# A change to a kernel

A Trainium2 kernel in Tile. Each change is traced through the code before it is run; then its result is given, and at the end why.

## The inputs

From the reference program:

~~~python
D_MODEL = 1024
BATCH = 1
SEQ = 1024
DEPTH = 1
CHUNK = 64
SUB = 16
N_SUB = CHUNK // SUB
EPS = 1e-6
A_HEADS = 8
A_DK = 128
A_KEY = A_HEADS * A_DK
A_DV = D_MODEL // A_HEADS
B_HEADS = 4
B_KEY = D_MODEL // 2
B_DK = B_KEY // B_HEADS
B_DV = D_MODEL // B_HEADS
B_RANK = 16
B_GATE_NORM = 16.0
C_HEADS = 8
C_DK = 128
C_KEY = C_HEADS * C_DK
C_DV = D_MODEL // C_HEADS
C_CONV = 4
C_QKV = 2 * C_KEY + D_MODEL
D_FF = 4 * D_MODEL
N_BRANCH = 3
SPLITS = (A_KEY, A_KEY, D_MODEL, D_MODEL,
          B_KEY, B_KEY, D_MODEL, B_RANK, D_MODEL,
          C_QKV, C_HEADS, C_HEADS, D_MODEL,
          N_BRANCH * D_MODEL)
N_IN = 2 * A_KEY + 2 * D_MODEL + 2 * B_KEY + 2 * D_MODEL + B_RANK + C_QKV + 2 * C_HEADS + D_MODEL + N_BRANCH * D_MODEL
_first_inputs = first_inputs
_narrow_inputs = first_inputs
D_MIX = D_MODEL
HEAD_DIM = 64
A_WIDTH = 3 * D_MIX // 8
A_HEADS_2 = A_WIDTH // HEAD_DIM
A_BLOCK = 128
B_WIDTH = 3 * D_MIX // 8
B_HEADS_2 = B_WIDTH // HEAD_DIM
def setup_inputs(seed=0):
    out = dict(first_inputs(seed))
    for name, value in second_inputs(seed + 1).items():
        if name != "x":
            out[name + "_2"] = value
    return out
def setup_inputs(seed=0):
    import zlib
    import numpy as np
    out = dict(_drawn_inputs(seed))
    spreads = {}
    factors = {'norm_mix_g_2': 8.0,
     'a_v_norm_g_2': 8.0,
     'a_spatial_w_2': 2.679,
     'a_spatial_b_2': 8.0,
     'b_conv_b_2': 8.0,
     'b_rg_w_2': 8.0,
     'b_rg_b_2': 64.0,
     'b_ig_w_2': 7.202,
     'b_ig_b_2': 64.0,
     'b_lambda_2': 4.785,
     'c_a_re_2': 64.0,
     'c_a_im_2': 39.048,
     'c_log_dt_2': 6.667,
     'c_b_re_2': 58.112,
     'c_b_im_2': 59.992,
     'c_c_re_2': 57.696,
     'c_c_im_2': 60.248,
     'c_glu_w_2': 7.092,
     'c_glu_b_2': 8.0,
     'mix_out_norm_g_2': 8.0,
     'norm_ffn_g_2': 8.0,
     'router_group_w_2': 4.708,
     'router_group_b_2': 8.0,
     'router_expert_w_2': 5.799,
     'router_expert_b_2': 64.0,
     'expert_w_gate_2': 4.708,
     'expert_w_up_2': 4.353,
     'expert_w_down_2': 4.366,
     'final_norm_g_2': 8.364}
    for name, (base, spread) in spreads.items():
        noise = np.random.default_rng([zlib.crc32(name.encode()), seed]).standard_normal(out[name].shape)
        drawn = base * np.exp(spread * noise) if base else spread * noise
        out[name] = jnp.asarray(drawn.astype(out[name].dtype))
    for name, factor in factors.items():
        out[name] = (out[name] * factor).astype(out[name].dtype)
    return out
~~~

## The kernel

This version passes the check below. Parts that the changes do not touch are left out, as marked.

~~~python
import math
from contextlib import ExitStack
import concourse.bass as bass
import concourse.tile as tile
from concourse import mybir
from concourse._compat import with_exitstack
import concourse._compat as _compat
def _quiet(msg, *args, **kwargs):
    pass
_compat.warn_once_per_call_stack = _quiet
_compat.log.warn_once_per_call_stack = _quiet
F32 = mybir.dt.float32
# ... lines 13 to 16 left out
OP = mybir.AluOpType
AX = mybir.AxisListType
PSUM = bass.MemoryType.PSUM
DRAM = bass.MemoryType.DRAM
POOL = mybir.EngineType.Pool
PE = mybir.EngineType.PE
T = 1024
D = 1024
NT = 8
EPS = 1e-6
PASSES = ((0, 0), (0, 1), (1, 0))
def bcast_rows(ap, n, parts=128):
    return bass.AP(tensor=ap.tensor, offset=ap.offset, ap=[[0, parts], [1, n]])
class Kern:
# ... lines 31 to 37 stand in the diff
        s.clk = 0.0
        s.cst = ctx.enter_context(tc.tile_pool(name="cst", bufs=1))
        s.dr = ctx.enter_context(tc.tile_pool(name="dr", bufs=1, space=DRAM))
        s.pp = ctx.enter_context(tc.tile_pool(name="pp", bufs=1, space=PSUM))
        s.consts()
    def emit(s, name, ap, view=None):
        if name in s.dbg:
            d = s.dbg[name]
            s.nc.sync.dma_start(view(d) if view else d, ap)
    def pool(s, name, side=None):
        return s.tc.tile_pool(name=name, bufs=1, side=side, reuse_waits="tile")
    def mm(s, out, a, b, start=True, stop=True, **kw):
        n, m = math.prod(b.shape[1:]), math.prod(a.shape[1:])
        s.clk += (max(n, 2 * m) if b.dtype == F32R else 4 * max(n, m)) / 2400.0
        return s.nc.tensor.matmul(out, a, b, start=start, stop=stop, **kw)
# ... lines 53 to 56 left out
        return s.pp.tile([128, 512], F32, name="pd", tag="pd", bufs=4)
    def psl(s):
        return s.pp.tile([128, 512], F32, name="pl", tag="pl", bufs=2)
    def pss(s):
        return s.pp.tile([128, 512], F32, name="ps", tag="ps", bufs=1)
    def pst(s):
        return s.pp.tile([128, 512], F32, name="pt", tag="pt", bufs=1)
    def consts(s):
        nc, cst = s.nc, s.cst
        with s.pool("cw") as w:
# ... lines 67 to 78 left out
            s.ident = cst.tile([128, 128], F32, name="ident")
            nc.vector.tensor_scalar(s.ident, dff, 0.0, None, op0=OP.is_equal)
            s.ge = cst.tile([128, 128], F32, name="ge")
            nc.vector.tensor_scalar(s.ge, dff, 0.0, None, op0=OP.is_ge)
            s.mneg = cst.tile([128, 128], F32, name="mneg")
            nc.vector.tensor_scalar(s.mneg, s.ge, 1.0, 1e30, op0=OP.subtract, op1=OP.mult)
            s.ones = cst.tile([128, 128], F32, name="ones")
            nc.vector.memset(s.ones, 1.0)
            s.gt = gt = cst.tile([128, 128], F32, name="gt")
            nc.vector.tensor_scalar(gt, dff, 0.0, None, op0=OP.is_gt)
            s.lev = {}
            for h in (1, 2, 4, 8, 16):
                a = w.tile([128, 128], F32, name="lva", bufs=2)
                nc.vector.scalar_tensor_tensor(a, xf, float(h), gt, op0=OP.is_ge, op1=OP.mult)
# ... lines 93 to 100 stand in the diff
        nc.gpsimd.tensor_tensor(out, out, s.mhalf[:, :n], op=OP.pow)
    def split(s, dst, src, n):
        s.nc.scalar.copy(dst[:, 0], src)
        s.nc.vector.tensor_sub(dst[:, 1], src, dst[:, 0].bitcast(F32))
    def piece(s, parts, k, at=None):
        raw = s.wp.tile([128, 512], F32, name="wr", tag="wr", bufs=2)
        off = 0
        for ap in parts:
            n = ap.shape[2]
            s.nc.sync.dma_start(raw.rearrange("p (k n) -> p k n", k=k)[:, :, off:off + n], ap)
# ... lines 111 to 115 left out
            w = wp.tile([128, 2, 512], F32R, name="wh", tag=tag, bufs=bufs)
        else:
            w = at
        rv = raw.rearrange("p (k n) -> p k n", k=k)[:, :, :off]
# ... lines 120 to 131 left out
    def g_dense_ch(s, hT, W, evac, ths=(0, 1), ns=(0, 1)):
        acc = {}
        for kp in range(4):
            for n in ns:
                for th in ths:
# ... lines 137 to 139 left out
                    for k in range(2):
                        for i, (a, b) in enumerate(PASSES):
                            s.mm(ps, W[kp][:, a, k, n * 128:(n + 1) * 128], hT[th][:, b, 2 * kp + k, :],
# ... lines 143 to 149 left out
    def g_dense_tok(s, hT, W, evac, tps=range(4)):
        acc = {}
        for kp in range(4):
            for tp in tps:
# ... lines 154 to 156 left out
                for j in range(2):
                    t = 2 * tp + j
                    for k in range(2):
                        for i, (a, b) in enumerate(PASSES):
                            s.mm(ps[:, j * 256:(j + 1) * 256],
# ... lines 162 to 176 left out
    def drive(s, blocks, queues):
        cur, state = None, [None] * len(queues)
        while True:
            best, moved = None, False
            for n, q in enumerate(queues):
                if state[n] is None:
                    if not q:
                        continue
                    state[n] = [q.pop(0), s.clk, None]
                st = state[n]
                if st[2] is not None:
                    if not st[2]():
                        continue
                    st[1:] = [max(st[1], s.clk), None]
                if st[1] > s.clk:
                    best = st[1] if best is None else min(best, st[1])
                    continue
                w = next(st[0], False)
                if w is False:
                    state[n] = None
                else:
                    st[1:] = [s.clk, w] if callable(w) else [s.clk + w, None]
                moved = True
                break
            if moved:
                continue
            if cur is None:
                for i, (ok, fn) in enumerate(blocks[:s.AHEAD]):
                    if ok is None or ok():
                        cur = fn()
                        blocks.pop(i)
                        break
            if cur is not None:
                if next(cur, False) is False:
                    cur = None
            elif best is not None:
                s.idle = getattr(s, "idle", 0) + best - s.clk
                s.clk = best
            else:
                assert not blocks and not any(state), "stuck"
                return
    def to_T(s, src, dst, t4):
        nc = s.nc
        for g in range(2):
            pt = s.psl()
# ... lines 222 to 229 left out
    def phase0(s, hT):
        nc, A = s.nc, s.A
# ... lines 232 to 234 left out
        def norm(t):
            xt = s.wc.tile([128, D], F32, name="xt", tag="wc", bufs=3)
            nc.sync.dma_start(xt, x[t])
            h = s.wc.tile([128, D], F32, name="h0", tag="ic", bufs=4)
# ... lines 239 to 252 left out
    def phase1(s):
        nc, tc, A = s.nc, s.tc, s.A
        O = s.OFF
        w_in = A["w_in"][0]
        yT_d = s.dr.tile([D, T], F32, name="yT_d")
        with ExitStack() as es:
            hp = es.enter_context(s.pool("hT1"))
            hT = [hp.tile([128, 2, 8, 512], F32R, name=f"hT{i}") for i in range(2)]
            s.wc = es.enter_context(s.pool("wc"))
            wk = es.enter_context(s.pool("wk"))
            s.wk = wk
            s.nb_d = s.dr.tile([32, 1024], F32, name="nb_d")
            s.yb_d = s.dr.tile([32, 1024], F32, name="yb_d")
            s.Y = s.wc.tile([128, 8, 128], F32, name="Y")
            nc.gpsimd.memset(s.Y, 0.0)
            s.x = s.phase0(hT)
            for t in range(4):
                next(s.x)
            s.params1()
            with tc.manual_schedule(engines={PE}):
                s.units(hT, w_in, yT_d)
        return yT_d
    def units(s, hT, w_in, yT_d):
# ... lines 276 to 282 stand in the diff
            return lambda: free[tag] >= n
        def flush(j):
            if {("A", 2 * j), ("A", 2 * j + 1), ("B", j), ("C", 2 * j), ("C", 2 * j + 1)} <= flag:
                QF.append(s.flush_y(j, yT_d))
        def gate(key, tag, off_g, off_m, onorm):
            def fn():
                free[tag] -= 1
                G = yield from s.gates(hT, w_in, off_g, off_m, onorm, tag, 2 if tag == "G" else 1)
                flag.add(key)
                s.Gs[key] = G
# ... lines 293 to 296 left out
        blocks = []
        def first():
            free["ic"] -= 2
            free["ia"] -= 3
            P = P0
            W1 = s.wcols(w_in, (O["c_q"], 128), (O["c_k"], 128),
                         at=(V0[:, 0], V0[:, 1], (s.wk, "wa", 2), (s.wk, "wa", 2)))
            W2 = s.wcols(w_in, (O["a_q"], 128), (O["a_f"], 128), at=(None, None, None, (s.wk, "G", 2)))
            outs, ev1 = s.conv_block((0, 8))
            qkf, ev2 = s.branch_a(0)
            n = 0
            for W, ev in ((W1, ev1), (W2, ev2)):
                for _ in s.g_dense_ch(hT, W, ev, ths=(0,)):
                    n += 1
# ... lines 311 to 317 stand in the diff
            yield from s.g_dense_ch(hT, W2, ev2, ths=(1,))
            QA.append(s.gla(qkf, ("A", 0), 0, 0, 128, 0, 0.5, True, flush))
        blocks.append((None, first))
        for j in range(4):
            for hh in range(2):
                h = 2 * j + hh
                P = dict(h=h, j=j, hh=hh) if h else P0
                def cqk(P=P, h=h):
                    free["ic"] -= 2
                    W = s.wcols(w_in, (O["c_q"] + h * 128, 128), (O["c_k"] + h * 128, 128))
# ... lines 328 to 330 left out
                    QC.append(s.chain_c(P, flush))
                def cv(P=P, h=h):
                    free["ic"] -= 1
                    W = s.wcols(w_in, (O["c_v"] + h * 128, 128))
# ... lines 335 to 337 left out
                    flag.add(("cv", h))
                def aqf(h=h, j=j, hh=hh):
                    free["ia"] -= 3
                    W = s.wcols(w_in, (O["a_q"] + h * 128, 128), (O["a_f"] + h * 128, 128))
                    qkf, ev = s.branch_a(h)
                    yield from s.g_dense_ch(hT, W, ev)
                    QA.append(s.gla(qkf, ("A", h), j, hh * 128, 128, hh * 128, 0.5, True, flush))
                def v(j=j, off=O["a_i"], key="VA"):
                    free["V"] -= 1
                    s.V = yield from s.v_block(hT, w_in, off + j * 256)
                    flag.add((key, j))
                if h:
                    blocks.append((ready("ic", 2), cqk))
                blocks.append((ready("ic", 1), cv))
                if hh == 0:
                    blocks.append((ready("V", 1), v))
                if h:
                    blocks.append((ready("ia", 3), aqf))
                blocks += [gate(("GA", h), "G", O["a_g"] + h * 128, O["m"] + h * 128, on["hgrn_onorm"]),
                           gate(("GC", h), "Gc", O["c_g"] + h * 128, O["m"] + 2048 + h * 128,
                                on["gdn_onorm"])]
            def bqk(j=j):
# ... lines 360 to 372 stand in the diff
        wk = s.wk
        lg = wk.tile([128, 8], F32, name="lg")
        nc.scalar.dma_start(lg, A["hgrn_lb_logits"][0].rearrange("(h p) -> p h", p=128))
        e = wk.tile([128, 8], F32, name="lbe")
        nc.vector.tensor_sub(e, lg, lg)
        nc.scalar.activation(e, e, AF.Exp)
        r = wk.tile([128, 8], F32, name="lbr")
# ... lines 380 to 384 left out
        s.lb_half = cst.tile([128, 8], F32, name="lb_half")
        nc.vector.tensor_scalar(s.lb_half, lb, -0.5, 0.5, op0=OP.mult, op1=OP.add)
        s.lb_nhalf = cst.tile([128, 8], F32, name="lb_nhalf")
        nc.vector.tensor_scalar(s.lb_nhalf, lb, 0.5, -0.5, op0=OP.mult, op1=OP.add)
        s.lb_off = cst.tile([128, 8], F32, name="lb_off")
        nc.vector.tensor_add(s.lb_off, s.lb_half, lb)
        s.on = {}
        for n, w in (("hgrn_onorm", 128), ("gla_onorm", 256), ("gdn_onorm", 128)):
            t = cst.tile([128, w], F32, name=n)
            nc.scalar.dma_start(t, bcast_rows(A[n], w))
            s.on[n] = t
        s.gkb = cst.tile([128, 4], F32, name="gkb")
        nc.scalar.dma_start(s.gkb, A["gla_b_gk"][0].rearrange("(h p) -> p h", p=128))
# ... lines 398 to 404 stand in the diff
        v = w_in.rearrange("(k p) n -> p k n", p=128)
        nc.scalar.dma_start(raw[:, :, 0:16], v[:, :, O["b_gk"]:O["b_gk"] + 16])
# ... lines 407 to 413 stand in the diff
                for i, (a, b) in enumerate(PASSES):
                    s.mm(ps[:32], ws[:, a, k * 32:(k + 1) * 32], hT[th][:, b, k, :],
# ... lines 416 to 440 stand in the diff
                                s.ident[:32, :32])
        ab = wk.tile([128, 2, 8, 8], F32, name="cab")
        pv = pt[:, :256].rearrange("p (c n) -> p c n", c=8)
        for i in range(2):
            nc.vector.tensor_copy(ab[:, i].rearrange("p h c -> p c h"), pv[:, :, 16 + 8 * i:24 + 8 * i])
        dtb = wk.tile([128, 2, 8], F32, name="dtb")
        nc.scalar.dma_start(dtb[:, 0], bcast_rows(A["gdn_dt_bias"], 8))
        nc.scalar.dma_start(dtb[:, 1], bcast_rows(A["gdn_a_log"], 8))
        ea = wk.tile([128, 8], F32, name="ea")
        nc.scalar.activation(ea, dtb[:, 1], AF.Exp)
        xa = wk.tile([128, 8, 8], F32, name="xa")
        nc.vector.tensor_add(xa, ab[:, 0], dtb[:, 0, :, None].to_broadcast([128, 8, 8]))
        u = wk.tile([128, 8, 8], F32, name="xu")
        nc.scalar.activation(u, xa, AF.Abs)
        nc.scalar.activation(u, u, AF.Exp, scale=-1.0)
        nc.scalar.activation(u, u, AF.Ln, bias=1.0)
        nc.vector.scalar_tensor_tensor(u, xa, 0.0, u, op0=OP.max, op1=OP.add)
        la = xa.rearrange("p h c -> p (h c)")
        nc.vector.scalar_tensor_tensor(la.rearrange("p (h c) -> p h c", h=8), u, -1.0,
                                       ea[:, :, None].to_broadcast([128, 8, 8]),
                                       op0=OP.mult, op1=OP.mult)
        s.beta = cst.tile([128, 64], F32, name="beta")
        nc.scalar.activation(s.beta, ab[:, 1].rearrange("p h c -> p (h c)"), AF.Tanh, scale=0.5)
# ... lines 464 to 466 left out
        s.mm(pb[:, :64], s.ge, la)
        s.mm(pb[:, 64:128], s.ones, la)
        s.bcol = cst.tile([128, 64], F32, name="bcol")
        nc.vector.tensor_copy(s.bcol, pb[:, :64])
        s.alast = cst.tile([128, 64], F32, name="alast")
        nc.scalar.activation(s.alast, pb[:, 64:128], AF.Exp)
        s.kds = cst.tile([128, 64], F32, name="kds")
        nc.vector.tensor_sub(s.kds, pb[:, 64:128], s.bcol)
        nc.scalar.activation(s.kds, s.kds, AF.Exp)
        s.nbe = cst.tile([128, 64], F32, name="nbe")
        nc.scalar.activation(s.nbe, s.bcol, AF.Exp)
        nc.vector.scalar_tensor_tensor(s.nbe, s.nbe, -1.0, s.beta, op0=OP.mult, op1=OP.mult)
        s.hbeta = cst.tile([128, 64], F32, name="hbeta")
        nc.vector.tensor_scalar(s.hbeta, s.beta, 0.5, None, op0=OP.mult)
        s.rows = s.dr.tile([2, 64, 128], F32, name="rows")
        yield 2.0
        pr = s.pst()
        s.tr(pr[:64, 0:128], s.bcol, s.ident)
        s.tr(pr[:64, 128:256], s.beta, s.ident)
        rw = s.wc.tile([64, 256], F32, name="rw", tag="oc", bufs=1)
# ... lines 487 to 494 stand in the diff
        W = s.wcols(w_in, (off_g, 128), (off_m, 128))
        ob = onorm[:, None, :].to_broadcast([128, 2, 128])
        def ev(tp, ps):
            t = wk.tile([128, 2, 256], F32, name="tg", tag="te", bufs=s.B_TE)
            nc.scalar.activation(t, ps, AF.Tanh, scale=0.5)
            nc.gpsimd.tensor_scalar(t[:, :, 128:], t[:, :, 128:], 1.0, None, op0=OP.add)
            nc.gpsimd.tensor_mul(t[:, :, 128:], t[:, :, 128:], ob)
            nc.vector.scalar_tensor_tensor(t[:, :, :128], t[:, :, :128], 1.0, ps[:, :, :128],
                                           op0=OP.add, op1=OP.mult)
            nc.vector.tensor_mul(G[:, 2 * tp:2 * tp + 2], t[:, :, :128], t[:, :, 128:])
        yield from s.g_dense_tok(hT, W, ev)
        return G
    def finish(s, y, po, cs, dv, G, gc, rho, osc, first):
        nc, wk = s.nc, s.wk
        n = len(cs)
        sq = wk.tile([128, 512], F32, name="osq", tag="tmp2", bufs=2)
# ... lines 511 to 524 left out
        tmp = None if first else wk.tile([128, 512], F32, name="oy", tag="tmp2", bufs=2)
        for i, c in enumerate(cs):
            dst = y[:, c, gc:gc + dv] if first else tmp[:, i * dv:(i + 1) * dv]
            for e in range(dv // 128):
                x = slice(e * 128, (e + 1) * 128)
                nc.vector.scalar_tensor_tensor(dst[:, x], pv[:, i, x], r[:, i:i + 1], G[e][:, c],
# ... lines 531 to 534 left out
    def gla(s, qkf, key, j, vc, dv, gc, osc, first, flush):
        nc, wk, flag, free = s.nc, s.wk, s.flag, s.free
        q, k, f = qkf
        AT = wk.tile([128, 8, 128], F32, name="AT", tag="wa", bufs=2)
        idb = s.ident[:, None, :].to_broadcast([128, 4, 128])
        yield 2.5
        for g in range(2):
            ps = s.psl()
            for c in range(4):
                x = slice((4 * g + c) * 128, (4 * g + c + 1) * 128)
                s.mm(ps[:, c * 128:(c + 1) * 128], k[:, x], q[:, x])
# ... lines 546 to 550 left out
        while h <= 64:
            if h <= 16:
                ps = s.psl()
                m = 64 // h
                for c in range(8):
                    x = slice(c * 128, (c + 1) * 128)
                    s.mm(ps[:, c * 64:(c + 1) * 64], k[:, x],
                         q[:, x].rearrange("p (b two h) -> p b two h", two=2, h=h)[:, :, 1])
                mb = s.lev[h].rearrange("p (b two h) -> p b two h", two=2, h=h)[:, None, :, 1]
                nc.vector.copy_predicated(
                    AT.rearrange("p c (b two h) -> p c b two h", two=2, h=h)[:, :, :, 1],
                    mb.to_broadcast([128, 8, m, h]),
                    ps.rearrange("p (c b h) -> p c b h", c=8, h=h))
            elif h == 32:
                ps = s.psl()
                for b in (0, 64):
                    for c in range(8):
                        o = c * 128 + b
                        s.mm(ps[b:b + 32, c * 32:(c + 1) * 32], k[:, o:o + 32], q[:, o + 32:o + 64],
# ... lines 570 to 572 left out
            else:
                ps = s.psl()
                for c in range(8):
                    s.mm(ps[:64, c * 64:(c + 1) * 64], k[:, c * 128:c * 128 + 64],
                         q[:, c * 128 + 64:(c + 1) * 128], tile_position=(0, 0))
                nc.vector.tensor_copy(AT[:64, :, 64:], ps[:64].rearrange("p (c i) -> p c i", c=8))
            nb = T // (2 * h)
# ... lines 580 to 582 left out
            t1 = tv[:, :, 1:2].to_broadcast([128, nb, h])
            t0 = tv[:, :, 0:1].to_broadcast([128, nb, h])
            nc.gpsimd.tensor_mul(kv[:, :, 0], kv[:, :, 0], t1)
            nc.vector.tensor_mul(qv[:, :, 1], qv[:, :, 1], t0)
            nt = wk.tile([128, nb], F32, name="tot", tag="tmp2" if h == 1 else f"tot{2 * h}",
# ... lines 588 to 593 left out
        for g in range(2):
            pt = s.psl()
# ... lines 596 to 599 left out
        if key[0] == "A":
            need = {("VA", j), ("G" + key[0], key[1])}
        else:
            need = {("VB", j), ("GB", j, 0), ("GB", j, 1)}
        yield lambda: need <= flag and (j == 0 or ("Y", j - 1) in flag)
        yield 1.5
        G = [s.Gs[x] for x in sorted(need) if x[0] != "VA" and x[0] != "VB"]
# ... lines 607 to 611 left out
        for c in range(8):
# ... lines 613 to 616 left out
            if c < 7:
                pk = s.psl()
                s.mm(pk[:, :dv], KT[:, c], v)
# ... lines 620 to 625 left out
            s.mm(o, AT[:, c], v, stop=(S is None))
            if S is not None:
                s.mm(o, q[:, c * 128:(c + 1) * 128], S, start=False)
            S = S2[:, :dv]
            if c % n == n - 1:
                s.finish(s.yacc[j], po, list(range(c - n + 1, c + 1)), dv, G, gc, None, osc, first)
# ... lines 632 to 634 left out
        free["ia"] += 3
        free["G"] += len(G)
        if key[0] == "B" or key[1] % 2:
            free["V"] += 1
        flag.add(key)
        flush(j)
    def v_block(s, hT, w_in, off):
        nc, wk = s.nc, s.wk
        V = wk.tile([128, 8, 256], F32, name="V", tag="V", bufs=1)
        W = s.wcols(w_in, (off, 256))
        yield from s.g_dense_tok(hT, W, lambda tp, ps: nc.scalar.copy(V[:, 2 * tp:2 * tp + 2], ps))
        return V
    def branch_a(s, h):
        nc, wk = s.nc, s.wk
        q = wk.tile([128, T], F32, name="aq", tag="ia", bufs=3)
        k = wk.tile([128, T], F32, name="ak", tag="ia", bufs=3)
        f = wk.tile([128, T], F32, name="af", tag="ia", bufs=3)
        def ev(n, th, ps):
            x = slice(th * 512, (th + 1) * 512)
            t = wk.tile([128, 512], F32, name="ta", tag="te", bufs=s.B_TE)
            nc.scalar.activation(t, ps, AF.Tanh, scale=0.5)
            if n == 0:
                nc.vector.scalar_tensor_tensor(q[:, x], t, 1.0, ps, op0=OP.add, op1=OP.mult)
            else:
                nc.scalar.activation(f[:, x], t, AF.Identity, scale=s.lb_half[:, h:h + 1],
                                     bias=s.lb_off[:, h:h + 1])
# ... lines 661 to 663 left out
    def branch_b(s, hT, w_in, j):
        nc, wk, O = s.nc, s.wk, s.OFF
        W = s.wcols(w_in, (O["b_q"] + j * 128, 128), (O["b_k"] + j * 128, 128))
        q = wk.tile([128, T], F32, name="bq", tag="ia", bufs=3)
        k = wk.tile([128, T], F32, name="bk", tag="ia", bufs=3)
        f = wk.tile([128, T], F32, name="bf", tag="ia", bufs=3)
        nc.scalar.dma_start(f, s.fB[j])
# ... lines 671 to 674 left out
    def flush_y(s, j, yT_d):
        nc, wk = s.nc, s.wk
        y = s.yacc[j]
        yield s.W_FL
        for n in range(2):
            for g in range(2):
                pt = s.psl()
# ... lines 682 to 688 left out
        s.flag.add(("Y", j))
    def conv_silu(s, R, ci, role):
        nc, wk = s.nc, s.wk
        acc = s.wc.tile([128, T], F32, name=f"cv_{role}", tag="ic", bufs=4)
        nc.scalar.activation(acc, R, AF.Copy, scale=s.cw[:, 3, ci:ci + 1])
        for i in range(1, 4):
            nc.vector.scalar_tensor_tensor(acc[:, i:], R[:, :T - i], s.cw[:, 3 - i, ci:ci + 1],
                                           acc[:, i:], op0=OP.mult, op1=OP.add)
        for th in range(2):
            x = slice(th * 512, (th + 1) * 512)
            t = wk.tile([128, 512], F32, name="ct", tag="te", bufs=s.B_TE)
            nc.scalar.activation(t, acc[:, x], AF.Tanh, scale=0.5)
            nc.vector.scalar_tensor_tensor(acc[:, x], t, 1.0, acc[:, x], op0=OP.add, op1=OP.mult)
        return acc
    def conv_block(s, cis):
        nc, wk = s.nc, s.wk
        outs = []
        R = {}
        def ev(n, th, ps):
            if th == 0:
                R[n] = s.wc.tile([128, T], F32, name="raw", tag="raw", bufs=s.B_RAW)
            nc.scalar.copy(R[n][:, th * 512:(th + 1) * 512], ps)
            if th == 1:
                outs.append(s.conv_silu(R[n], cis[n], n))
        return outs, ev
    def tok_ss(s, src, keep, ss):
        nc, wk = s.nc, s.wk
        for g in range(2):
# ... lines 717 to 719 left out
            sq = wk.tile([128, 512], F32, name="csq", tag="tmp2", bufs=2)
# ... lines 721 to 726 left out
    def prep_c(s, P):
        nc, wk = s.nc, s.wk
        h, q, k = P["h"], P["q"], P["k"]
        hc = slice(h * 8, h * 8 + 8)
        def bc(t):
            return t[:, hc, None].to_broadcast([128, 8, 128])
        br = s.wc.tile([128, 8, 128], F32, name="br", tag="br", bufs=1)
        nc.scalar.dma_start(br.rearrange("p c i -> p (c i)"), bcast_rows(s.rows[0, h * 8], T))
        be = s.wc.tile([128, 8, 128], F32, name="be", tag="be", bufs=1)
        nc.scalar.dma_start(be.rearrange("p c i -> p (c i)"), bcast_rows(s.rows[1, h * 8], T))
        E = s.wc.tile([128, 8, 128], F32, name="E", tag="E", bufs=1)
        nc.vector.tensor_sub(E, br, bc(s.bcol))
        nc.gpsimd.tensor_add(E, E, s.mneg[:, None, :].to_broadcast([128, 8, 128]))
        nc.scalar.activation(E, E, AF.Exp)
        nc.scalar.activation(br, br, AF.Exp)
        nc.gpsimd.tensor_mul(be, be, E)
        yield s.W_PC
        Kt = s.wc.tile([128, 8, 128], F32, name="Kt", tag="wc", bufs=3)
        ss = wk.tile([128, 8], F32, name="css", bufs=3)
        yield from s.tok_ss(k, Kt, ss)
        s.free["ic"] += 1
        rk = wk.tile([128, 8], F32, name="rk", bufs=2)
        s.rsqrt(rk, ss, 1.0, 4 * EPS, 8)
        nc.vector.tensor_mul(Kt, Kt, rk[:, :, None].to_broadcast([128, 8, 128]))
# ... lines 751 to 755 left out
        kT = s.wc.tile([128, T], F32, name="kT", tag="wc", bufs=3)
# ... lines 757 to 763 left out
        for dst, rhs in ((be, kT), (E, q)):
            for g in range(2):
                ps = s.pst()
                for c in range(4):
                    x = slice((4 * g + c) * 128, (4 * g + c + 1) * 128)
                    s.mm(ps[:, c * 128:(c + 1) * 128], kT[:, x], rhs[:, x])
# ... lines 770 to 777 left out
        P.update(Kt=Kt, kT=kT, N=be, Q=E)
    def prep_v(s, P):
        nc, wk = s.nc, s.wk
        h, v = P["h"], P["v"]
        P["B"] = B = s.wc.tile([128, 8, 128], F32, name="Bv", tag="wc", bufs=3)
        for g in range(2):
# ... lines 784 to 786 left out
            sc = s.hbeta[:, h * 8 + 4 * g:h * 8 + 4 * g + 4, None].to_broadcast([128, 4, 128])
            nc.vector.tensor_mul(B[:, 4 * g:4 * g + 4], pt.rearrange("p (c d) -> p c d", c=4), sc)
            yield s.W_T
        s.free["ic"] += 1
    def base_inverse(s):
        nc, wk = s.nc, s.wk
        nb = s.wc.tile([128, 32, 32], F32, name="nb", tag="br", bufs=1)
        for g in range(4):
            nc.scalar.dma_start(nb[32 * g:32 * g + 32].rearrange("p j i -> p (j i)"), s.nb_d)
        X = s.wc.tile([128, 8, 32], F32, name="Xt", bufs=1)
        pr = s.wc.tile([128, 8, 32], F32, name="prd", bufs=1)
# ... lines 798 to 801 left out
        for i in range(1, 32):
            nc.vector.tensor_mul(pr[:, :, :i], X[:, :, :i],
                                 nb[:, None, :i, i].to_broadcast([128, 8, i]))
# ... lines 805 to 808 left out
    def inverse(s, P):
        nc, wk = s.nc, s.wk
# ... lines 811 to 814 left out
        X = s.wc.tile([128, 8, 128], F32, name="X", tag="br", bufs=1)
# ... lines 816 to 824 left out
        Tm = s.wc.tile([128, 8, 64], F32, name="Tm", tag="oc", bufs=1)
        for a in (0, 64):
# ... lines 827 to 829 left out
            for c in range(8):
                s.mm(ps[xb, c * 32:(c + 1) * 32], N[xa, c, xb], X[xa, c, xa],
# ... lines 832 to 836 left out
            for c in range(8):
                s.mm(ps[xa, c * 32:(c + 1) * 32], Tm[xb, c, :32], Y[xb, c, xb],
# ... lines 839 to 842 left out
            if a == 0:
                ps = s.pst()
                for c in range(8):
                    s.mm(ps[xb, c * 32:(c + 1) * 32], Y[xb, c, xb], Tm[xb, c, :32],
# ... lines 847 to 851 left out
        ps = s.pst()
        for c in range(8):
            s.mm(ps[up, c * 64:(c + 1) * 64], N[lo, c, up], X[lo, c, lo],
# ... lines 855 to 857 left out
        ps = s.pst()
        for c in range(8):
            s.mm(ps[lo, c * 64:(c + 1) * 64], Tm[up, c], Y[up, c, up],
                 tile_position=(64, 0))
        nc.scalar.mul(Y[lo, :, up], ps[lo].rearrange("p (c i) -> p c i", c=8), -1.0)
        yield s.W_T
    def chain_c(s, P, flush):
        nc, wk, h, j, hh, flag = s.nc, s.wk, P["h"], P["j"], P["hh"], s.flag
        yield from s.prep_c(P)
        yield lambda: ("cv", h) in flag
        yield from s.prep_v(P)
# ... lines 869 to 874 stand in the diff
                w = next(it, None)
            if w is None:
                break
            yield w
        need = {("GC", h), ("A", h)}
        yield lambda: need <= flag
        S = None
        for c in range(8):
            x = slice(c * 128, (c + 1) * 128)
            if c % 4 == 0:
                oc = s.wc.tile([128, 512], F32, name="oc", tag="oc", bufs=1)
            pb = s.pst()
            pk, pv, pS, po = (pb[:, i * 128:(i + 1) * 128] for i in range(4))
            def mm(o, a, b, start=False, stop=True):
                s.mm(o, a, b, start=start, stop=stop, skip_group_check=True)
            if S is None:
                r = P["B"][:, c]
            else:
                mm(pk, P["kT"][:, x], S, True)
# ... lines 894 to 897 left out
                yield s.W_R
            mm(pv, s.Y[:, c], r, S is None)
# ... lines 900 to 903 left out
            mm(po, P["Q"][:, c], vn, stop=S is None)
            if S is not None:
                mm(po, P["q"][:, x], S)
            if c < 7:
                mm(pS, P["Kt"][:, c], vn)
# ... lines 909 to 915 left out
            with s.tc.high_priority(s.PRC):
                nc.scalar.copy(oc[:, (c % 4) * 128:(c % 4 + 1) * 128], po)
            S = S2
            if c % 4 == 3:
                s.finish(s.yacc[j], oc, list(range(c - 3, c + 1)), 128, [s.Gs["GC", h]], hh * 128,
                         P["rho"][:, c - 3:c + 1], 128.0 ** -0.5, False)
            yield s.W_H
        s.free["ic"] += 1
        s.free["Gc"] += 1
        flag.add(("C", h))
# ... lines 926 to 930 left out
    def residual(s, pool, row, x_src, x_dst, gpost, gnext, hT, t, hr=2):
# ... lines 932 to 945 left out
    def phase2(s, hp, yT_d, x1_d):
        nc, tc, A = s.nc, s.tc, s.A
        w = A["w_out"][0].rearrange("(k p) n -> p k n", p=128)
        yv = yT_d.rearrange("(k p) t -> p k t", p=128)
        hT = [None, None]
        with s.pool("pw") as pw, s.pool("p2") as pl:
            yT = [hp.tile([128, 2, 8, 512], F32R, name="yT", tag="hT", bufs=2) for _ in range(2)]
            W = []
            for k in range(8):
                for kw in {0: (0, 1, 2, 3), 4: (4, 5, 6, 7)}.get(k, ()):
                    W.append([s.piece([w[:, kw:kw + 1, nh * 512:(nh + 1) * 512]], 1,
# ... lines 957 to 979 left out
    def phase3(s, hp, hT, x1_d, x2_d):
        nc, tc, A = s.nc, s.tc, s.A
# ... lines 982 to 984 left out
        with s.pool("p3") as pl:
            acc = pl.tile([128, 8, D], F32, name="acc")
            ups = {}
            def expand(fb):
                U = ups[fb] = {}
                def ev(n, th, ps):
                    if th == 0:
                        U[n] = pl.tile([128, 2, T], F32R, name="uT", tag="uT", bufs=s.LATE * 2)
# ... lines 993 to 998 left out
                s.dense_ch(hT, s.wcols(up, (fb * 256, 256)), ev)
            def contract(fbs, P, t, nh):
                ps = s.psd()
                n = 0
                for fb, p in zip(fbs, P):
                    for k in range(2):
                        for a, b in PASSES:
                            nc.tensor.matmul(ps, ups[fb][k][:, a, t * 128:(t + 1) * 128], p[k][:, b, 0, :],
# ... lines 1007 to 1014 left out
            def rows(fb, nh, at=None):
                return [s.piece([dv[:, 2 * fb + k:2 * fb + k + 1, nh * 512:(nh + 1) * 512]], 1, at)
                        for k in range(2)]
            for fb in range(16 - s.LATE):
                expand(fb)
                for nh in range(2):
                    P = rows(fb, nh)
                    for t in range(8):
                        contract([fb], [P], t, nh)
                if fb == 1:
# ... lines 1025 to 1027 left out
            for fb in late:
                expand(fb)
            with s.pool("p3b") as pb:
                gp = s.gain(pb, "ln_mlp_post")
                gn = s.gain(pb, "norm_mix_g_2")
                P = [[rows(fb, nh, (pb, "wd", 4 * s.LATE - 2) if nh == 0 or fb < 15 else None)
                      for fb in late] for nh in range(2)]
# ... lines 1035 to 1049 left out
    def s5_tables(s, pl):
        nc, A, cst = s.nc, s.A, s.cst
# ... lines 1052 to 1057 left out
        V.tensor_copy(src[:, 2], ldt[:, :, None].to_broadcast([8, 2, 64]))
        pt = s.pst()
# ... lines 1060 to 1064 left out
        are, aim, dt = k[:, 0], k[:, 1], k[:, 2]
        ex, th, sn, sh, em, c1, den, fr, fi, t, t2 = (k[:, i] for i in range(3, 14))
        nc.scalar.activation(dt, dt, AF.Exp)
        V.tensor_mul(ex, are, dt)
        V.tensor_mul(th, aim, dt)
        V.tensor_scalar(t, th, 0.15915494309189535, None, op0=OP.mult)
# ... lines 1071 to 1076 left out
        nc.scalar.activation(sh, th, AF.Sin, scale=0.5)
        nc.scalar.activation(em, ex, AF.Tanh, scale=0.5)
        nc.scalar.activation(t, ex, AF.Exp)
        V.scalar_tensor_tensor(em, t, 1.0, em, op0=OP.add, op1=OP.mult)
        s.r8 = cst.tile([128, 8], F32, name="r8")
        nc.scalar.activation(s.r8, ex, AF.Exp, scale=8.0)
        V.tensor_mul(c1, sh, sh)
        V.tensor_scalar(c1, c1, -2.0, None, op0=OP.mult)
        P = pl.tile([128, 2, 9, 8], F32, name="s5P")
# ... lines 1086 to 1106 left out
        for n in (1, 2, 4):
            lo, hi = slice(1, n + 1), slice(n + 1, 2 * n + 1)
            bc = [P[:, i, n:n + 1].to_broadcast([128, n, 8]) for i in range(2)]
# ... lines 1110 to 1116 left out
        s.cmul(B[:, 2], B[:, 3], B[:, 0], B[:, 1], fr[:, :, None].to_broadcast([128, 8, 16]),
               fi[:, :, None].to_broadcast([128, 8, 16]),
# ... lines 1119 to 1124 left out
        pt = s.pst()
# ... lines 1126 to 1132 left out
        for q in range(8):
            pw = [P[:, i, :, q:q + 1].to_broadcast([128, 9, 16]) for i in range(2)]
            cb = [C[:, i, q:q + 1].to_broadcast([128, 9, 16]) for i in range(2)]
            s.cmul(CP[:, 0, q], CP[:, 1, q], pw[0], pw[1], cb[0], cb[1],
                   tmp[:, :144].rearrange("p (a c) -> p a c", a=9))
            pw = [P[:, i, :8, q:q + 1].to_broadcast([128, 8, 16]) for i in range(2)]
            bb = [B[:, 2 + i, q:q + 1].to_broadcast([128, 8, 16]) for i in range(2)]
# ... lines 1140 to 1142 left out
        s.v_d = s.dr.tile([128, 2, 8, 144], F32, name="v_d")
        nc.scalar.dma_start(s.v_d, CP.rearrange("p a q t c -> p a q (t c)"))
        s.wt_d = s.dr.tile([128, 2, 8, 128], F32, name="wt_d")
# ... lines 1146 to 1154 left out
        s.k_d = s.dr.tile([16, 16, 128], F32, name="k_d")
        kt = pl.tile([16, 16, 128], F32, name="s5K")
        for g4 in range(4):
            ps = s.psl()
# ... lines 1159 to 1190 left out
        while n < 128:
            bc = [u[:, cur, i, :, None].to_broadcast([128, 8, n]) for i in range(2)]
# ... lines 1193 to 1196 left out
        s.z_d = s.dr.tile([128, 2, 8, 128], F32, name="z_d")
        nc.scalar.dma_start(s.z_d, Z)
    def phase4(s, hp, hT, x2_d, x3_d, hn_d, next_pools):
        nc, tc, A = s.nc, s.tc, s.A
# ... lines 1201 to 1203 left out
        def t4(name):
            return pl.tile([128, T], F32, name=name, tag="q4", bufs=17)
# ... lines 1206 to 1224 left out
        nc.scalar.activation(z[:, 0], lam, AF.Abs)
        nc.scalar.activation(z[:, 0], z[:, 0], AF.Exp, scale=-1.0)
# ... lines 1227 to 1238 left out
        gw = pl.tile([128, 2, 3, 128], F32, name="gwd")
        nc.gpsimd.memset(gw, 0.0)
        for i, n in enumerate(("b_rg_w_2", "b_ig_w_2")):
            for e in range(2):
                nc.scalar.dma_start(gw[e * 64:(e + 1) * 64, i, :, e * 64:(e + 1) * 64],
# ... lines 1244 to 1263 left out
        hs = [s.rglru(pl, t4, bx[m], m, cw, cb, rgb, igb, m4, gw) for m in range(2)]
        s.dense_ch(hT, s.wcols(w, (1024, 256)), ev_b(2))
        hs.append(s.rglru(pl, t4, bx[2], 2, cw, cb, rgb, igb, m4, gw))
        s.dense_ch(hT, s.wcols(w, (1280, 256)), ev_b(4))
        for m in range(3):
            nc.vector.tensor_mul(hs[m], hs[m], bg[m])
            yB.append(hs[m])
# ... lines 1271 to 1312 left out
        for m in range(3):
            u = uv[3 + m]
            for g in range(2):
                ps = s.psl()
# ... lines 1317 to 1322 left out
                nc.vector.tensor_add(t, ps.rearrange("p (b i) -> p b i", b=4),
                                     bs[:, m:m + 1].to_broadcast([128, 4, 128]))
                uu = u[:, g * 512:(g + 1) * 512]
                nc.vector.tensor_mul(uu, uu, t.rearrange("p b i -> p (b i)"))
            yA.append(u)
        return s.project(hp, t4, e9, yA, yB, yC, x2_d, x3_d, hn_d, next_pools)
    def rglru(s, pl, t4, x, m, cw, cb, rgb, igb, m4, gw):
# ... lines 1330 to 1337 left out
        for th in range(2):
# ... lines 1339 to 1466 left out
    def project(s, hp, t4, e9, yA, yB, yC, x2_d, x3_d, hn_d, next_pools):
        nc, tc, A, pl = s.nc, s.tc, s.A, s.p4
# ... lines 1469 to 1472 left out
        wr = pl.tile([128, 8, 20], F32, name="wr")
# ... lines 1474 to 1509 left out
        def add(o, ps, r, t):
            with tc.high_priority(s.PRI):
                V.scalar_tensor_tensor(o, ps, r[:, t:t + 1], o, op0=OP.mult, op1=OP.add)
# ... lines 1513 to 1539 left out
        for k in range(3):
            for nh in range(2):
                raw = s.wp.tile([128, 512], F32, name="wr", tag="wr", bufs=2)
# ... lines 1543 to 1617 left out
    def route(s, lg, lo, hi, tl):
# ... lines 1619 to 1632 left out
        G = lg[:, lo:hi, 0:4]
# ... lines 1634 to 1637 left out
        gw = tl("gw2", n)
        V.tensor_reduce(gw, ge, axis=AX.X, op=OP.add)
# ... lines 1640 to 1661 left out
        ps = s.pss()
# ... lines 1663 to 1702 left out
        if hi == 8:
# ... lines 1704 to 1708 left out
            s.ia = s.mo.tile([128, 128], I32, name="ia")
# ... lines 1710 to 1717 left out
    def load(s, n, after=None):
        A, P = s.A, s.parts
# ... lines 1720 to 1735 left out
    def weight(s, e, i):
        P = s.parts[6 * e:6 * e + 6]
# ... lines 1738 to 1741 left out
    def moe(s, hn_d, y_d):
        nc, tc, A = s.nc, s.tc, s.A
        V = nc.vector
        with s.pool("me") as pl:
# ... lines 1746 to 1773 left out
            def body(e, xTs, blocks, pre, tail):
                nb = len(blocks)
                P = [[s.psd(), s.psd()] for _ in range(nb)]
# ... lines 1777 to 1877 left out
        nc, tc, A = s.nc, s.tc, s.A
# ... lines 1879 to 1954 left out
~~~

## The check

Each version is built for the chip and then run in the instruction-level simulator with its race detector on. The run must end, and the outputs must be finite and agree with the reference within bounds. A version can fail by a data race, a semaphore race, a deadlock, NaN or inf, wrong values, a read of memory that it has not written, or a refusal by the build. The simulator fills memory that was never written with NaN and refuses most reads of bytes that still belong to an earlier tile. Tile gives a tile its slot at its first write; tiles of one tag take their slots in the order in which the code first writes them, while other ready work may be reordered; a deadlock over slots is found when the kernel is built.

## Change 1, to the kernel above

~~~diff
--- before.py
+++ after.py
@@ -31,7 +31,7 @@
     PRI, PRC = 4000, 8000
     AHEAD = 6
     W_Q0, W_LV, W_S, W_FI, W_T, W_H, W_BI = 3.0, 2.2, 1.0, 4.5, 1.3, 1.0, 40.0
-    W_FL, W_PC, W_R = 12.0, 14.0, 1.0
+    W_FL, W_PC, W_R, W_FB = 12.0, 14.0, 1.0, 8.0
     B_RAW, B_TE, LATE, B_RW, ROUTE, EARLY = 2, 2, 2, (10, 4), 6, 6
     def __init__(s, ctx, tc, A, out, dbg):
         s.ctx, s.tc, s.nc, s.A, s.out, s.dbg = ctx, tc, tc.nc, A, out, dbg or {}
@@ -93,8 +93,9 @@
                 m = cst.tile([128, 128], mybir.dt.uint8, name=f"lv{h}")
                 nc.vector.scalar_tensor_tensor(m, xf, float(2 * h), a, op0=OP.is_lt, op1=OP.mult)
                 s.lev[h] = m
-        s.mhalf = cst.tile([128, 16], F32, name="mhalf")
-        nc.vector.memset(s.mhalf, -0.5)
+        s.mhalf = cst.tile([128, 17], F32, name="mhalf")
+        nc.vector.memset(s.mhalf[:, :16], -0.5)
+        nc.vector.memset(s.mhalf[:, 16:], -1.0 / 16.0)
     def rsqrt(s, out, in_, scale, eps, n):
         nc = s.nc
         nc.vector.tensor_scalar(out, in_, scale, eps, op0=OP.mult, op1=OP.add)
@@ -276,7 +277,7 @@
         O = s.OFF
         free = s.free = dict(ic=4, ia=3, G=2, Gc=1, V=1)
         s.flag = flag = set()
-        QC, QF, QA = [], [], []
+        QC, QF, QA, QB = [], [], [], []
         s.yacc = {}
         on = s.on
         def ready(tag, n):
@@ -311,7 +312,7 @@
                     if n % 8 == 6:
                         next(s.x)
                     yield
-            QC.append(s.small1(hT, w_in))
+            QC.append(s.small1(hT, w_in, QB))
             yield from s.g_dense_ch(hT, W1, ev1, ths=(1,))
             P["q"], P["k"] = outs
             QC.append(s.chain_c(P, flush))
@@ -360,13 +361,13 @@
                 free["ia"] -= 3
                 qkf = yield from s.branch_b(hT, w_in, j)
                 QA.append(s.gla(qkf, ("B", j), j, 0, 256, 0, 128.0 ** -0.5, False, flush))
-            blocks.append((lambda: free["ia"] >= 3 and "small1" in flag, bqk))
+            blocks.append((lambda: free["ia"] >= 3 and "fB" in flag, bqk))
             for e in range(2):
                 blocks.append(gate(("GB", j, e), "G", O["b_g"] + j * 256 + e * 128,
                                    O["m"] + 1024 + j * 256 + e * 128,
                                    on["gla_onorm"][:, e * 128:(e + 1) * 128]))
             blocks.append((ready("V", 1), lambda v=v, j=j: v(j, O["b_v"], "VB")))
-        s.drive(blocks, [QC, QF, QA])
+        s.drive(blocks, [QC, QF, QA, QB])
         print("CLK", s.clk, "IDLE", s.idle)
     def params1(s):
         nc, A, cst = s.nc, s.A, s.cst
@@ -398,7 +399,7 @@
         s.cw = cst.tile([128, 4, 24], F32, name="cw")
         for i in range(4):
             nc.scalar.dma_start(s.cw[:, i], A["gdn_conv"][0][i].rearrange("(c p) -> p c", p=128))
-    def small1(s, hT, w_in):
+    def small1(s, hT, w_in, QB):
         nc, A, cst, wk = s.nc, s.A, s.cst, s.wk
         O = s.OFF
         raw = s.wc.tile([128, 8, 32], F32, name="wsr", tag="be", bufs=1)
@@ -407,7 +408,8 @@
         nc.scalar.dma_start(raw[:, :, 16:32], v[:, :, O["c_a"]:O["c_a"] + 16])
         ws = s.wc.tile([128, 2, 256], F32R, name="wss", tag="br", bufs=1)
         s.split(ws, raw.rearrange("p k n -> p (k n)"), 256)
-        sm = s.wc.tile([32, T], F32, name="sm", tag="E", bufs=1)
+        s.free["G"] -= 1
+        sm = s.wk.tile([32, T], F32, name="sm", tag="G", bufs=2)
         for th in range(2):
             ps = s.psl()
             for k in range(8):
@@ -416,25 +418,8 @@
                          start=(k == 0 and i == 0), stop=(k == 7 and i == 2))
             yield 0.0
             nc.vector.tensor_copy(sm[:, th * 512:(th + 1) * 512], ps[:32])
-        gw = s.wc.tile([16, 512], F32, name="gw", tag="oc", bufs=1)
-        nc.scalar.dma_start(gw, A["gla_w_gk"][0])
-        s.fB = s.dr.tile([4, 128, T], F32, name="fB")
-        yield 3.0
-        for h in range(4):
-            f = s.wc.tile([128, T], F32, name="fb", tag="raw", bufs=s.B_RAW)
-            for th in range(2):
-                ps = s.psl()
-                s.mm(ps, gw[:, h * 128:(h + 1) * 128], sm[:16, th * 512:(th + 1) * 512])
-                ab = wk.tile([128, 512], F32, name="gab", tag="tmp2", bufs=2)
-                nc.scalar.activation(ab, ps, AF.Abs, bias=s.gkb[:, h:h + 1])
-                nc.scalar.activation(ab, ab, AF.Exp, scale=-1.0)
-                nc.scalar.activation(ab, ab, AF.Ln, bias=1.0)
-                mn = wk.tile([128, 512], F32, name="gmn", tag="tmp2", bufs=2)
-                nc.vector.tensor_scalar(mn, ps, s.gkb[:, h:h + 1], 0.0, op0=OP.add, op1=OP.min)
-                nc.vector.tensor_sub(mn, mn, ab)
-                nc.scalar.activation(f[:, th * 512:(th + 1) * 512], mn, AF.Exp, scale=1.0 / 16.0)
-                yield 4.0
-            nc.scalar.dma_start(s.fB[h], f)
+        s.sm = sm
+        yield 2.0
         pt = s.pst()
         for c in range(8):
             s.tr(pt[:, c * 32:(c + 1) * 32], sm[:, c * 128:(c + 1) * 128],
@@ -487,8 +472,32 @@
         nc.vector.tensor_copy(rw, pr[:64, :256])
         for i in range(2):
             nc.scalar.dma_start(s.rows[i], rw[:, i * 128:(i + 1) * 128])
-        s.flag.add("small1")
+        QB.append(s.decay_b())
         yield 4.0
+    def decay_b(s):
+        nc, A, wk = s.nc, s.A, s.wk
+        gw = s.wc.tile([16, 512], F32, name="gw", tag="oc", bufs=1)
+        nc.scalar.dma_start(gw, A["gla_w_gk"][0])
+        s.fB = s.dr.tile([4, 128, T], F32, name="fB")
+        yield 3.0
+        for h in range(4):
+            f = s.wc.tile([128, T], F32, name="fb", tag="raw", bufs=s.B_RAW)
+            for th in range(2):
+                ps = s.psl()
+                s.mm(ps, gw[:, h * 128:(h + 1) * 128], s.sm[:16, th * 512:(th + 1) * 512])
+                ab = wk.tile([128, 512], F32, name="gab", tag="tmp2", bufs=2)
+                nc.scalar.activation(ab, ps, AF.Abs, bias=s.gkb[:, h:h + 1])
+                nc.scalar.activation(ab, ab, AF.Exp, scale=-1.0)
+                nc.gpsimd.tensor_scalar(ab, ab, 1.0, None, op0=OP.add)
+                nc.gpsimd.tensor_tensor(ab, ab, s.mhalf[:, 16:17].to_broadcast([128, 512]), op=OP.pow)
+                mn = wk.tile([128, 512], F32, name="gmn", tag="tmp2", bufs=2)
+                nc.vector.tensor_scalar(mn, ps, s.gkb[:, h:h + 1], 0.0, op0=OP.add, op1=OP.min)
+                nc.scalar.activation(mn, mn, AF.Exp, scale=1.0 / 16.0)
+                nc.gpsimd.tensor_mul(f[:, th * 512:(th + 1) * 512], mn, ab)
+                yield s.W_FB
+            nc.scalar.dma_start(s.fB[h], f)
+        s.free["G"] += 1
+        s.flag.add("fB")
     def gates(s, hT, w_in, off_g, off_m, onorm, tag="G", bufs=2):
         nc, wk = s.nc, s.wk
         G = wk.tile([128, 8, 128], F32, name="G", tag=tag, bufs=bufs)
@@ -869,6 +878,7 @@
         with s.tc.high_priority(s.PRC):
             s.base_inverse()
         yield s.W_BI
+        yield lambda: "fB" in flag
         it = s.inverse(P)
         while True:
             with s.tc.high_priority(s.PRC):
~~~

### Trace

1. The hunks, in order:
 - Constant `W_FB = 8.0` is added.
 - `mhalf` grows from [128,16] to [128,17], with two memsets (-0.5, and -1/16 in column 16).
 - A fourth queue `QB` is created and passed to `small1` and `drive`.
 - `bqk` now waits on "fB" instead of "small1".
 - `sm` moves from pool `wc` tag "E" (bufs 1) to `wk` tag "G" (bufs 2), with `free["G"] -= 1`.
 - The decay loop leaves `small1` and becomes `decay_b`, keeping tags "oc", "raw", "tmp2" and `psl`; `Ln` and the subtraction become a GpSimd add, pow and multiply.
 - `chain_c` gets `yield lambda: "fB" in flag` before `inverse`.

2. Constants. Does any reader take an unwritten column? `rsqrt` reads `s.mhalf[:, :n]`; the printed call has n = 8, and columns 0..15 are memset. `decay_b` reads column 16, written by the second memset. Both stand in `consts`, which `__init__` calls, before phase1. The data grows by 4 bytes per partition.

3. Arithmetic. Old: exp((min(x,0) - ln(1+e^-|x|))/16). New: exp(min(x,0)/16) times (1+e^-|x|)^(-1/16). These are equal. The base of pow lies in (1, 2], so the result lies in about 0.958..1: neither NaN nor inf. `mn` still takes `ps + gkb` and then min 0, and `ab` takes Abs with the same bias.

4. Operand legality. GpSimd must not touch PSUM. Its three operations read `ab`, `mn` and `s.mhalf` and write `ab` and `f`, all in SBUF. `ps` is read only by ScalarE (Abs) and VectorE (`tensor_scalar`). pow on GpSimd already stands in `rsqrt`. The operand `s.mhalf[:, 16:17].to_broadcast([128, 512])` stretches a dim of size 1, the form `P[:, i, n:n+1].to_broadcast` also uses. `add` followed by `pow` on GpSimd is elementwise on the same partitions, so each core reads only what it wrote itself; Tile adds the waits, within GpSimd as well as across engines.

5. Slots of tag "G". `sm` is 1024 * 4 = 4096 bytes per partition, and a gate tile is 8*128*4 = 4096, so the slot size holds. Who owns the two slots when `sm` is first written? `W2` placed one piece at `(s.wk, "G", 2)`, which is 2*512*4 = 4096 bytes. `sm` takes the other. The next G tile is the ("GA",0) gate, in a block after `first`; the W2 piece has its last reader inside `first` (`g_dense_ch(hT, W2, ev2, ths=(1,))`), so that slot frees before the gate's evacuation needs it.

6. Counter of "G". It starts at 2. `small1` subtracts 1 before its first yield, while `cur` is still `first`, so no gate can have seen 2. GA0 takes it to 0. GA1 waits until gla A0 adds 1 or `decay_b` adds 1. gla A0 needs only {VA0, GA0}, so it proceeds. GB(0,0) and GB(0,1) share GA1's condition and stand behind it, so they cannot overtake it. `free["G"] += 1` comes after the last read of `s.sm`.

7. Lifetime of `sm`. `small1` reads it for the transposes and `decay_b` reads `s.sm[:16, ...]` in all 8 trips. The object is kept in `s.sm`, and Tile releases it after its last accessor. The first read of `s.fB[j]` is in `branch_b`, gated by "fB", which is set after the fourth store was emitted; Tile tracks that DRAM tile.

8. Tag "oc", one slot. Order in the code: `rw` in `small1`, then `gw`, since `QB.append(s.decay_b())` follows the stores of `rw`. `gw` stays open over 8 segments. Could `Tm` (tag "oc") be first written while later readers of `gw` are still to be issued? PE order would then lock up. `Tm` is in `inverse`, whose first `next` comes after the new wait on "fB", and the `oc` of the chunk loop comes later still. `prep_c` prints no use of "oc"; its lines 751 to 755 and 757 to 763 are left out. The new wait covers the printed users.

9. Tag "raw", two slots. In `first`, R[0] and R[1] both open at th 0 and close at th 1. `decay_b` may write its first `f` before that. Then `f` waits on GpSimd while PE goes on with W1 at th 1, ScalarE copies R[0] and `conv_silu` ends its use. `conv_silu` uses "ic" and "te", not "tmp2", so nothing it needs is held by the decay. Later, `cqk` closes R[0] before R[1] opens (n outer, th inner), so at most one R and one `f` are open: two slots suffice. A middle trip (h = 1) closes `f` with its DMA before the next `f` opens.

10. Tag "tmp2", two slots, and `psl`, two banks. Each decay segment needs `ab` and `mn` together and keeps one `psl` bank until `mn` has read it. The old loop had the same pair. What is new is the company: `decay_b` can now interleave with `chain_c`'s `tok_ss` (`sq`, "tmp2"), and gla's h == 1 total is also in "tmp2". Could the total stay open while `mn` queues behind it, a `sq` behind `mn` with the single "pt" bank, and gla's h = 2 matmul behind that bank? This needs the total open over a yield and both other segments inside that window of about 2.2. The lines 588 to 593 and 717 to 726 that would settle it are left out. Rough clock from the end of `small1`: decay segments at 3, 11, 19, 27; `tok_ss` near 19; gla's first level past 20. The three are close but need not meet in one window. This stays open, as a possibility only.

11. Queue order. Could `aqf` for head 2 overtake `bqk(0)` while "fB" is unset? gla A2 would then wait for ("Y",0) in front of gla B0 in `QA`: "stuck". That needs `free["ia"] >= 3` after gla A1 with "fB" unset. "fB" comes about 3 + 8*8 = 67 after `small1`. gla A0 begins near 17, with seven levels of about 2.2 and eight chunks after its gates, and `aqf(1)` must wait for it before A1 goes through the same. A1 ends well past 67, so `bqk(0)` becomes ready first.

12. Does `chain_c(0)` deadlock on "fB"? `decay_b` waits on no flag, only on time, in its own queue. The chain reaches the wait after 14 + 40 and more, near when "fB" arrives. base_inverse uses "br", "Xt" and "prd", none of them held by the decay.

13. Weighing. Values, legality and written bytes close. The riskiest new access is `gw` in "oc", open across the interleaved chain; the line `yield lambda: "fB" in flag` closes it. The remaining risk is a slot deadlock over "tmp2" and `psl` from step 10, possible but not shown. The forecast is a pass.

Verdict before the run: it passes the check (chance of passing: 75 in 100).

### Result

The version passed the check.

## Why change 1 passed

A near version deadlocked:

~~~text
DeadlockException: Deadlock detected!
Tile prd_2931 (needed by I-2932, InstMemset from kernel.py::805) is waiting for a slot of tag 'prd' (without tag= or offset=, a tile's tag is its name) of pool 'wc' (bufs=1); all of that tag's slots are held by prd_1272.
Tile rw_717 (needed by I-718, InstTensorCopy from kernel.py::472) is waiting for a slot of tag 'oc' of pool 'wc' (bufs=1); all of that tag's slots are held by gw_570.
Tile wh_1034 (needed by I-1035, InstTensorCopy from kernel.py::123) is waiting for a slot of tag 'wh' (without tag= or offset=, a tile's tag is its name) of pool 'wp' (bufs=3); all of that tag's slots are held by wh_1029, wh_810, wh_815.
[cut]
~~~

From that version to this one:

~~~diff
--- before.py
+++ after.py
@@ -313,6 +313,5 @@
                         next(s.x)
                     yield
-            QC.append(s.small1(hT, w_in))
-            QB.append(s.decay_b())
+            QC.append(s.small1(hT, w_in, QB))
             yield from s.g_dense_ch(hT, W1, ev1, ths=(1,))
             P["q"], P["k"] = outs
@@ -401,5 +400,5 @@
         for i in range(4):
             nc.scalar.dma_start(s.cw[:, i], A["gdn_conv"][0][i].rearrange("(c p) -> p c", p=128))
-    def small1(s, hT, w_in):
+    def small1(s, hT, w_in, QB):
         nc, A, cst, wk = s.nc, s.A, s.cst, s.wk
         O = s.OFF
@@ -410,5 +409,6 @@
         ws = s.wc.tile([128, 2, 256], F32R, name="wss", tag="br", bufs=1)
         s.split(ws, raw.rearrange("p k n -> p (k n)"), 256)
-        sm = s.wc.tile([32, T], F32, name="sm", tag="E", bufs=1)
+        s.free["G"] -= 1
+        sm = s.wk.tile([32, T], F32, name="sm", tag="G", bufs=2)
         for th in range(2):
             ps = s.psl()
@@ -473,4 +473,5 @@
         for i in range(2):
             nc.scalar.dma_start(s.rows[i], rw[:, i * 128:(i + 1) * 128])
+        QB.append(s.decay_b())
         yield 4.0
     def decay_b(s):
@@ -496,4 +497,5 @@
                 yield s.W_FB
             nc.scalar.dma_start(s.fB[h], f)
+        s.free["G"] += 1
         s.flag.add("fB")
     def gates(s, hT, w_in, off_g, off_m, onorm, tag="G", bufs=2):
@@ -877,4 +879,5 @@
             s.base_inverse()
         yield s.W_BI
+        yield lambda: "fB" in flag
         it = s.inverse(P)
         while True:
~~~

The easiest place to break is tag "oc" of pool `wc`, which has one slot. `gw` takes it and is read by the matmuls of all 8 decay segments, with yields between them. Any other "oc" tile first written inside that span waits for `gw`, and PE keeps the order in which the code issues.

In the near version `QB.append(s.decay_b())` stood right after `QC.append(s.small1(hT, w_in))`, so both generators ran together. The message shows the result: `rw_717` waits for "oc", held by `gw_570`. Likely `gw`'s remaining matmuls stand on PE behind work that needs `rw` or the single "pt" bank it must empty. The `prd` and `wh` waits are likely downstream; the report is cut.

Here `QB.append(s.decay_b())` follows the copy into `rw` and the stores to `s.rows`, so `rw` is first written before `gw` and its last reader is already issued. At the other end, `yield lambda: "fB" in flag` keeps `Tm`, and the later `oc`, from being written until all of `gw`'s readers are issued. The diff also takes `sm` out of tag "E", which has one slot: there `E` of `prep_c` would have waited for the reads of `sm` in all 8 decay segments. The cut report does not show that wait, and neither change was run alone. What removing only that wait would do is not run.

That a slot is given at first write comes from the check's description; that a later tile of the tag waits while an earlier one holds it is what the message shows.

On a chip. No chip run of this version is shown, and a pass in the simulator leaves that open.

The trace in hindsight. Step 8 decided it: it ordered `rw` before `gw` and closed `Tm` with the new flag wait. Step 5 checked that `sm` fits tag "G", but no step says that leaving tag "E" frees `E` of `prep_c` from the decay's reads. The recounts hold: 3 + 8*8 = 67, seven gla levels, 4096 bytes for both `sm` and a gate tile.

Step 10's doubt about "tmp2" and `psl` rested on left-out lines; the pass shows that no such cycle arises in this build's order. The same holds for "oc" in the left-out part of `prep_c` (step 8) and for the "raw" slots (step 9). Step 11's "gla A0 begins near 17" is a guess; the pass settles only that the driver did not end "stuck".

To carry over. When a block moves into a generator that interleaves with others, check each single-slot tile it holds across yields: every other tile of that tag should have its readers issued before the first write, or be first written only after the last read is issued, by a flag set behind it or by standing later in the same queue.
